# A change to a kernel

A Trainium2 kernel in raw Bass. Each change is traced through the code before it is run; then its result is given, and at the end why.

## The inputs

From the reference program:

~~~python
D_MODEL = 1024
BATCH = 1
SEQ = 256
DEPTH = 2
GRID_W = 64
CTX_LEN = 256
EPS = 1e-6
NEG_INF = -1e30
ROPE_THETA = 10000.0
Q_BLOCK = 128
DA_HEADS = 4
DA_HEAD_DIM = 64
DA_QK_WIDTH = DA_HEADS * 2 * DA_HEAD_DIM
DA_V_WIDTH = DA_HEADS * 2 * DA_HEAD_DIM
ROPE_AXIS = DA_HEAD_DIM // 2
ROPE_HALF = ROPE_AXIS // 2
SG_CHUNK = 128
SG_GROUPS = 4
SG_WIDTH = 512
SG_GROUP_DIM = SG_WIDTH // SG_GROUPS
NA_HEADS = 8
NA_HEAD_DIM = 64
NA_WIDTH = NA_HEADS * NA_HEAD_DIM
NA_ROWS_MAX = 8
NA_COLS = 16
N_BRANCH = 3
BRANCH_WIDTH = 512
OFF_KA = 0
OFF_VA = OFF_KA + DA_QK_WIDTH
OFF_KC = OFF_VA + DA_V_WIDTH
OFF_VC = OFF_KC + NA_WIDTH
KV_COLS = OFF_VC + NA_WIDTH
OFF_QA = KV_COLS
OFF_QC = OFF_QA + DA_QK_WIDTH
OFF_ZB = OFF_QC + NA_WIDTH
OFF_GATE = OFF_ZB + 2 * SG_WIDTH
IN_COLS = OFF_GATE + N_BRANCH * D_MODEL
N_GROUPS = 4
EXPERTS_PER_GROUP = 8
N_EXPERTS = N_GROUPS * EXPERTS_PER_GROUP
TOP_K = 2
D_EXPERT = 512
MOE_BLOCK = 128
DEPTH_2 = 1
BRANCH_WIDTH_2 = D_MODEL // 2
def setup_inputs(seed=0):
    out = dict(first_inputs(seed))
    for name, value in second_inputs(seed + 1).items():
        if name != "x":
            out[name + "_2"] = value
    return out
def setup_inputs(seed=0):
    import zlib
    import numpy as np
    out = dict(_drawn_inputs(seed))
    spreads = {}
    factors = {'g_norm_mix': 3.59,
     'da_lambda': 3.603,
     'da_subln_g': 14.854,
     'sg_ln_g': 5.183,
     'sg_ln_b': 7.244,
     'sg_b': 5.221,
     'na_rpb': 8.0,
     'moe_b_group': 29.186,
     'moe_b_router': 18.612,
     'b_alpha_2': 2.969,
     'gla_norm_g_2': 6.129,
     'b_gate_2': 8.0,
     'post_mix_g_2': 3.427,
     'pre_ffn_g_2': 3.37,
     'post_ffn_g_2': 17.386,
     'ff_conv_b_2': 4.956,
     'g_norm_ffn': 4.681}
    for name, (base, spread) in spreads.items():
        noise = np.random.default_rng([zlib.crc32(name.encode()), seed]).standard_normal(out[name].shape)
        drawn = base * np.exp(spread * noise) if base else spread * noise
        out[name] = jnp.asarray(drawn.astype(out[name].dtype))
    for name, factor in factors.items():
        out[name] = (out[name] * factor).astype(out[name].dtype)
    return out
~~~

## The kernel

This version passes the check below. Parts that the changes do not touch are left out, as marked.

~~~python
import math
from contextlib import ExitStack, contextmanager
import numpy as np
import concourse.bass as bass
from concourse import mybir
F32 = mybir.dt.float32
I32 = mybir.dt.int32
ALU = mybir.AluOpType
ACT = mybir.ActivationFunctionType
X = mybir.AxisListType.X
P = 128
D = 1024
KD = D // P
SEQ, CTX = 256, 256
NT = (SEQ + CTX) // P
DEPTH = 2
GRID_W, NA_COLS, NA_ROWS = 64, 16, 8
# ... lines 18 to 21 left out
N_EXP, N_GRP, PER_GRP = 32, 4, 8
D_EXP = 512
CAP = P // 2
COLS = 512
SLOT = 4096
NSLOT = 4
HOMES = 4
NOLIMIT = 1 << 20
N_BLK = (SEQ + CTX) // CAP
HALF = D // 2
D_HALF = D_EXP // 2
MOE_AHEAD = 8
KEPT_EXP = 2
PIECES = 4
N_BR = 3
# ... lines 37 to 39 left out
D_FF = 2816
FF_TILES = D_FF // P
UP_CHUNKS = FF_TILES // 2
DOWN_K = 4
DOWN_CHUNKS = -(-FF_TILES // DOWN_K)
def shape_constants():
    at, parts = {}, []
    def put(name, a):
        a = np.asarray(a, np.float32)
        full = np.zeros((P, a.shape[1]), np.float32)
        full[: a.shape[0]] = a
        at[name] = (sum(p.shape[1] for p in parts), a.shape[1])
# ... lines 52 to 71 left out
    first = np.concatenate(parts, axis=1)
# ... lines 73 to 90 left out
        self.full = ctx.enter_context(nc.semaphore(name + "_full"))
        self.free = ctx.enter_context(nc.semaphore(name + "_free"))
        self.fills = 0
        self.reads = 0
        self.seen = 0
    def fill(self):
        self.fills = self.fills + 1
        return 1
# ... lines 99 to 106 left out
        self.sem = ctx.enter_context(nc.semaphore(name))
        self.n = 0
        self.taken = {}
    def up(self, by=1):
        self.n = self.n + by
        return by
# ... lines 113 to 115 left out
class Turns:
    def __init__(self, *counted):
        self.counted = [(o, which, value_of(o, which), per) for o, which, per in counted]
    def turn(self, i):
        for o, which, base, per in self.counted:
            if which == "fills":
                o.fills = base + i * per
            elif which == "reads":
                o.reads = base + i * per
            elif which == "seen":
                o.seen = base + i * per
            else:
                o.n = base + i * per
    def done(self, n):
# ... lines 130 to 139 left out
ADA_CHUNKS = 6 * D // COLS
ADA_FIRST = 2 * D // COLS
ADA_BLOCKS = COLS // P
ADA_KINDS = 6 - 2
MOD_COLS = 6 * KD + KD
ADA_ROPE = (7, 4)
MERGE_TILES = KD + 4
MERGE_UNITS = D // P
SLOT_TILES = SLOT // P
# ... lines 149 to 156 stand in the diff
    return own + [("next", l, j) for j in range(ADA_FIRST) if l < DEPTH - 1]
def ring_order():
    placed = []
    p, q, r = 1, 0, 2
    def turn(chunks, slots):
        placed.extend((c, slots[i % len(slots)]) for i, c in enumerate(chunks))
    def dense(l, names, slots):
        turn([("in", l, n) for n in names], slots)
    for l in range(DEPTH):
        if l == 0:
            turn([("ada", l, j) for j in range(ADA_FIRST)], (r, SUMS))
        ada = late_chunks(l)
        dense(l, ("U", "V", "VA"), (p, q, r))
        if l == 0:
            turn(ada[:2], (SUMS,))
            dense(l, ("KA",), (p,))
            turn(ada[2:3], (SUMS,))
            dense(l, ("QA",), (q,))
            turn(ada[3:6], (SUMS, r, SUMS))
# ... lines 176 to 190 stand in the diff
        sums = [("sums", l, 0)]
        turn(sums, (SUMS,))
        b, a, c = [[("merge", l, MERGE_CHUNKS * i + j) for j in range(MERGE_CHUNKS)] for i in range(N_BR)]
        turn(b + a[:1] + [("bias", l, 0)] + a[1:], (r, q, p, r, q, p, r))
# ... lines 195 to 207 left out
def ring_turns():
    at, loads, before = {}, [0] * (NSLOT + HOMES), {}
    latest = [None] * (NSLOT + HOMES)
    for c, s in ring_order():
        before[c], latest[s] = latest[s], c
        at[c] = (s, loads[s])
        if c[0] != "sums":
            loads[s] += 1
# ... lines 216 to 221 stand in the diff
    ctx = ExitStack()
    with ctx:
        emit(nc, ctx, t, out)
def emit(nc, ctx, t, out):
    def tiles(l):
        return NT if l < DEPTH - 1 else SEQ // P
# ... lines 228 to 235 left out
    def count(name):
        return Count(nc, ctx, name)
    ring = [sb(f"ring{i}", [P, SLOT]) for i in range(NSLOT)]
    ring_loaded = [sem(f"ring_loaded{i}") for i in range(NSLOT + HOMES)]
    h = sb("h", [P, NT, D])
    xT = sb("xT", [P, KD, NT * P])
    heads = sb("heads", [P, 8192])
    values = sb("values", [P, 4096])
    branches = sb("branches", [P, 6144])
    work = sb("work", [P, 6144])
    tmp = sb("tmp", [P, 512])
# ... lines 247 to 258 left out
    def col(name, l=None):
# ... lines 260 to 271 left out
    qaT, kaT, qcT, kcT = [heads[:, 2048 * i:2048 * (i + 1)].rearrange("p (f n) -> p f n", f=4) for i in range(4)]
    gt1b, a2b, sh2b, gt2b = [heads[:, 2048 * i:2048 * (i + 1)].rearrange("p (s n) -> p s n", s=2) for i in range(4)]
    xhat = values[:, :].rearrange("p (t n) -> p t n", t=NT)
    va, vc = [values[:, 2048 * i:2048 * (i + 1)].rearrange("p (t n) -> p t n", t=NT) for i in range(2)]
    turned_k, turned_q = [values[:, 2048 + 1024 * i:3072 + 1024 * i].rearrange("p (f n) -> p f n", f=4) for i in range(2)]
# ... lines 277 to 293 left out
    gate_s = work[:, 0:1024].rearrange("p (b n) -> p b n", b=2)
# ... lines 295 to 313 left out
    x2T = xT[:, 0:4, :].rearrange("p k n -> p (k n)").rearrange("p (k n) -> p k n", k=KD)
    spare = xT[:, 4:8, :].rearrange("p k n -> p (k n)")
# ... lines 316 to 348 left out
    mix_g, ffn_g = heads[:, 5632:6656], heads[:, 6656:7680]
# ... lines 350 to 355 stand in the diff
    up_rows = work[:, 2560:3072].rearrange("p (f n) -> p f n", f=2)
    x_sums = spare.rearrange("p (m k n) -> p m k n", m=4, k=KD // 2)
    w_sums = [[a.rearrange("p (k n) -> p k n", k=KD // 2) for a in quarters] for quarters in (
        [branches[:, 1024 * m:1024 * (m + 1)] for m in range(4)],
        [branches[:, 4096:5120], branches[:, 5120:6144], values[:, 2048:3072], values[:, 3072:4096]])]
# ... lines 361 to 377 left out
    half_gate = stat[:, 164:164 + N_BR * MERGE_UNITS]
# ... lines 379 to 381 left out
    for l in range(DEPTH):
        nt = tiles(l)
        at, r = nt * N_EXP, {}
# ... lines 385 to 391 left out
        at = 1504
# ... lines 393 to 403 left out
    A = [Bank(nc, ctx, f"act_bank{i}") for i in range(2)]
    S = [Bank(nc, ctx, f"score_bank{i}") for i in range(2)]
    V = [Bank(nc, ctx, f"vec_bank{i}") for i in range(4)]
# ... lines 407 to 426 left out
    modrow_stored = sem("modrow_stored")
# ... lines 428 to 433 left out
    merge_done = count("merge_done")
# ... lines 435 to 463 left out
    x_summed, w_summed, w_differed = count("x_summed"), count("w_summed"), count("w_differed")
# ... lines 465 to 476 stand in the diff
    def in_loaded(l, name):
        s, n = AT["in", l, name]
        return ring_loaded[s], 16 * (n + 1)
    def token_quarter(row, col):
# ... lines 481 to 494 left out
    def at_bank(b):
        return (b.full, b.fills)
    def let_go(b):
        return (b.free, b.fills)
# ... lines 499 to 502 left out
    def added(l, i, d):
        if i == 0:
            return mark["product_free", l, i, d]
        return merge_done.sem, (N_BR - 1) * MERGE_UNITS * l + MERGE_UNITS * (i - 1) + d + 1
# ... lines 507 to 515 left out
    def _(pe):
        def slot_of(c):
            s, n = AT[c]
            pe.wait_ge(ring_loaded[s], 16 * (n + 1))
            return ring[s]
        def used(c, b):
            mark[("used",) + c] = at_bank(b)
# ... lines 523 to 525 left out
        def ada_part(j, b):
# ... lines 527 to 529 left out
            for k in range(KD):
# ... lines 531 to 535 left out
                if k == (KD // 2 if j == 0 else 0):
                    pe.wait_ge(ring_loaded[s], 16 * (n + 1))
# ... lines 538 to 642 left out
        def columns_chunk(c, n, behind_first=None):
# ... lines 644 to 659 left out
        def seven_chunk(l, name, by_rows=False):
            one, six, seven, five = A[0], V[1], V[2], V[3]
            n0 = summed_before(l, name)
            def product(m, b, w, x, first=True):
                pe.wait_ge(b.free, b.fills)
                for a in range(2):
                    for k in range(KD // 2):
                        c = slice(a * P, (a + 1) * P)
                        left, right = (x[:, k, c], w[:, k, :]) if by_rows else (w[:, k, c], x[:, k, :])
                        mm = pe.matmul(b.t[:, a * SEQ:(a + 1) * SEQ], left, right, start=(first and a == 0 and k == 0),
                                       stop=(a == 1 and k == KD // 2 - 1), skip_group_check=True)
                mm.then_inc(b.full, b.fill())
                mark["in7", l, name, m], mark["in7_free", l, name, m] = at_bank(b), let_go(b)
            t1, t2, t3, t4 = [token_sums[:, m] for m in range(4)]
            slot_of(("in", l, name))
            product(1, one, in_quarter(l, name, 0, 0), token_quarter(0, 0))
            pe.wait_ge(tokens_summed.sem, 4 * (l + 1))
            pe.wait_ge(slot_begun.sem, n0 + 2)
            product(5, five, in_quarter(l, name, 1, 0), t1)
            pe.wait_ge(slot_ended.sem, n0 + 1)
            product(6, six, in_quarter(l, name, 0, 0), t2)
            product(7, seven, seven_third, t3)
            product(2, one, in_quarter(l, name, 0, 1), token_quarter(1, 0), False)
            product(4, seven, in_quarter(l, name, 1, 1), t4, False)
            pe.wait_ge(slot_ended.sem, n0 + 2)
# ... lines 685 to 703 left out
                        mark["added", l, tile, g] = let_go(V[g])
        def projections(l):
# ... lines 706 to 751 left out
            def turn_yb(tiles_):
                for tile in tiles_:
                    pe.wait_ge(*mark["yb", l, tile])
                    turn_rows(yb, tile, S)
                    mark["yb_turned", l, tile] = let_go(S[tile % 2])
            def chunk(name, behind_first=None):
                if name in SEVENS[l]:
                    seven_chunk(l, name, name[0] == "V")
                elif name[0] == "V":
                    rows_chunk(("in", l, name))
                else:
                    columns_chunk(("in", l, name), (NT if name[0] == "K" else nt) * P, behind_first)
                    mark["columns", l, name] = [let_go(A[0]), let_go(A[1])]
            wa = slot_of(("in", l, "VA"))
            for tile in range(NT):
# ... lines 767 to 771 left out
                if l == 1 and tile == NT - 1:
                    turn_yb(range(nt))
                rows_group(b, wa, tile, KD // 2, KD)
                if tile == 1:
# ... lines 776 to 785 stand in the diff
        def merge_tile(l, i, t):
            c = ("merge", l, MERGE_CHUNKS * i + t // SLOT_TILES)
            if t % SLOT_TILES == 0:
                slot_of(c)
            c0 = t % SLOT_TILES * P
            return ring[AT[c][0]][:, c0:c0 + P]
        def merge_gate(l, i, d, g, xs, k0, k1):
# ... lines 793 to 818 left out
        def merge_between(l, i, item, per, g, y, xs=xT, ys=ysT):
# ... lines 820 to 886 left out
        def neighbourhood(l):
            pairs = [(tile, f) for tile in range(tiles(l)) for f in range(4)]
            parts = 2 * len(pairs) // MERGE_UNITS
            def scores(i):
# ... lines 891 to 894 left out
                for m in range(2):
                    r = 64 * m
                    pe.matmul(V[m].t[:, 0:len(kt) * P], qcT[r:r + 64, f, tile * P:(tile + 1) * P],
                              kcT[r:r + 64, f, kt[0] * P:NT * P], start=True, stop=True).then_inc(V[m].full, V[m].fill())
# ... lines 899 to 911 left out
            def value(i):
# ... lines 913 to 919 left out
                for j, k in enumerate(kt):
                    for m in range(2):
                        c0 = (2 * f + m) * 64
# ... lines 923 to 936 left out
                value(i)
# ... lines 938 to 951 stand in the diff
            b = V[2 + (tile % 2 if l < DEPTH else c)]
# ... lines 953 to 955 left out
            for k in range(k0, k1):
                if (tile, c, k) == (0, 0, KD - 1):
                    pe.wait_ge(*added(l, N_BR - 1, MERGE_UNITS - 1))
# ... lines 959 to 963 left out
                mark["summed", l, tile, c] = at_bank(b)
# ... lines 965 to 1074 left out
        def expert(l, q, loaded, gathers, first=False):
# ... lines 1076 to 1118 left out
            def turn(i, first):
                for q in range(MOE_AHEAD):
                    expert(l, q, lambda r: loads(q, r, i), gathers_of(l, q + 1) + MOE_AHEAD // 2 * i, first and q == 0)
# ... lines 1122 to 1373 left out
            def fill(i):
                if i % 2 == 0:
                    merge_gate(2, 0, i // 2, S[1], x2T, 0, KD)
                else:
                    merge_product(2, 0, i // 2, S[1], ys2T, 0, 4)
# ... lines 1379 to 1398 left out
                def product(m, b, w, x, first=True):
                    pe.wait_ge(b.free, b.fills)
                    for f in range(2):
                        for k in range(KD // 2):
                            mm = pe.matmul(b.t[:, f * P:(f + 1) * P], w[:, k, f * P:(f + 1) * P], x[:, k, :],
                                           start=(first and f == 0 and k == 0), stop=(f == 1 and k == KD // 2 - 1),
                                           skip_group_check=True)
                    mm.then_inc(b.full, b.fill())
                    mark["ff", i, m], mark["ff_free", i, m] = at_bank(b), let_go(b)
# ... lines 1408 to 1434 left out
                    mark["summed", 3, tile, half] = at_bank(b)
# ... lines 1436 to 1445 left out
                mark["used", "down", 2, c] = (down_used.sem, down_used.n)
# ... lines 1447 to 1481 left out
    def _(act):
        def evacuate(b, dst, func=ACT.Copy, n=512, shape=None, **kw):
# ... lines 1484 to 1491 left out
        def half_tanh(l, i, d, gate, emptied):
            n = tiles(l) * P
            b = mark["gate_bank", l, i, d]
            act.wait_ge(*mark["gate", l, i, d])
            if emptied is not None:
                act.wait_ge(*added(l, *emptied))
            kw = {}
            if l == DEPTH:
                q = BRANCH_ORDER[i] * MERGE_UNITS + d
                kw["bias"] = half_gate[:, q:q + 1]
            nc.scalar.activation(gate[:, 0:n], b.t[:, 0:n], ACT.Tanh, scale=0.5, **kw).then_inc(b.free, 1)
# ... lines 1503 to 1506 left out
        def added_squares(l, tile, junk):
            for g in range(2):
                half = slice(g * COLS, (g + 1) * COLS)
                act.wait_ge(*mark["added", l, tile, g])
# ... lines 1511 to 1517 left out
        def modulation():
# ... lines 1519 to 1521 left out
            for j in range(ADA_FIRST):
# ... lines 1523 to 1525 left out
                nc.scalar.activation(ada_parts[:, j * COLS:(j + 1) * COLS], b.t[:, :], ACT.Copy).then_inc(b.free, 1)
# ... lines 1527 to 1534 left out
        def norm_tile(l, tile):
# ... lines 1536 to 1543 left out
            for f in range(4):
                ins = nc.scalar.activation(xT[:, f, c], b.t[:, f * P:(f + 1) * P], ACT.Identity, scale=mod_a[:, f, s:s + 1],
                                           bias=mod_b[:, f, s:s + 1])
# ... lines 1547 to 1549 left out
        def turned(br, nt, scale=None):
            for tile in nt:
                dst = ysT[:, br, :, tile * P:(tile + 1) * P]
                if scale is None:
                    evacuate(S[tile % 2], dst, shape=4)
                else:
                    evacuate(A[tile % 2], dst, ACT.Identity, shape=4, scale=scale)
        def columns_chunk(dst, n, scale, behind_first=None):
            for f in range(4):
                evacuate(A[f % 2], dst[:, f, 0:n], n=n, scale=scale)
                if f == 0 and behind_first is not None:
                    behind_first()
        def seven_chunk(l, name, dst, scale=1.0):
            b = A[0]
            half = b.t[:, :].rearrange("p (a n) -> p a n", a=2)
            act.wait_ge(*mark["in7", l, name, 1])
            nc.scalar.activation(seven_kept, half, ACT.Copy, scale=scale).then_inc(b.free, b.read())
            act.wait_ge(*mark["in7", l, name, 2])
            nc.scalar.activation(dst, half, ACT.Copy, scale=scale).then_inc(b.free, b.read())
        def rotary_seven(l, name, dst, turned_):
            seven_chunk(l, name, dst[:, 0:2, 0:SEQ])
            act.wait_ge(A[0].free, A[0].reads)
            act.wait_ge(*mark["in7_free", l, name, 4])
# ... lines 1573 to 1579 stand in the diff
                nc.scalar.activation(dst[:, f, 0:n], b.t[:, 0:n], ACT.Copy, scale=scale)
# ... lines 1581 to 1588 stand in the diff
                if part_ == 0:
                    if tile >= 2:
# ... lines 1591 to 1617 left out
            for tile in range(NT):
                if nt < NT and nt <= tile + 1 and tile + 2 < NT:
                    norm_tile(l, tile + 2)
                if l == 1 and tile == NT - 1:
                    turned(1, range(nt))
                value_rows(tile)
            if "KA" in SEVENS[l]:
# ... lines 1625 to 1647 stand in the diff
        def differential(l):
            items = [(tile, hd) for tile in range(tiles(l)) for hd in range(4)]
# ... lines 1650 to 1671 left out
            nc.scalar.activation(mod_turned[0:n, :], A[0].t[0:n, 0:P], ACT.Copy).then_inc(A[0].free, A[0].read())
            resume("neighbourhood", l)
        def neighbourhood(l):
            pairs = [(tile, f) for tile in range(tiles(l)) for f in range(4)]
            parts = 2 * len(pairs) // MERGE_UNITS
            def exps(i):
                tile, f = pairs[i]
                n = n_keys(tile)
                for m in range(2):
                    q = 2 * (i % 2) + m
                    if i >= 2:
                        act.wait_ge(*mark["turned", l, i - 2, m])
# ... lines 1684 to 1691 left out
            def out(tile):
                b = V[2 + tile % 2]
                act.wait_ge(*mark["o_full", l, tile])
                nc.scalar.activation(ysT[:, 2, :, tile * P:(tile + 1) * P], b.t[:, :].rearrange("p (a n) -> p a n", a=4),
                                     ACT.Copy).then_inc(b.free, 1)
            exps(0)
            for i in range(len(pairs)):
# ... lines 1699 to 1706 left out
                    evacuate(A[m], mixT[:, m, 0:kt, :], n=kt * P, shape=kt)
                if i == 0:
# ... lines 1709 to 1718 stand in the diff
            before = h_done_mix(l) - OUT_CHUNKS * nt
            def half_squares(tile, c):
                act.wait_ge(h_done.sem, before + nt * c + tile + 1)
# ... lines 1722 to 1744 left out
        def expert(b, first=False, last=False):
# ... lines 1746 to 1767 left out
            def turn(first, last):
                for q in range(MOE_AHEAD):
                    if last and q == MOE_AHEAD - 1:
                        first_result()
                    expert(q % 2, first and q == 0, last and q == MOE_AHEAD - 1)
# ... lines 1773 to 1940 left out
                half_squares(V[2 + c].t[:, :], tile, c, 0.5, *mark["summed", 2, tile, c])
# ... lines 1942 to 1949 left out
                half_squares((V[2:], S)[1 - tile][c].t[:, :], tile, c, 1.0, *mark["summed", 3, tile, c])
    @block.vector
    def _(dve):
# ... lines 1953 to 1963 left out
        def gated_sum(l, i, d, gate):
            n = tiles(l) * P
            acc = merged[l][:, d, 0:n]
            b = mark["product_bank", l, i, d]
            dve.wait_ge(*mark["product", l, i, d])
            dve.wait_ge(*mark["gate_free", l, i, d])
            STT(out=acc if i == 0 else gate[:, 0:n], in0=gate[:, 0:n], scalar=1.0, in1=b.t[:, 0:n], op0=ALU.add,
                op1=ALU.mult).then_inc(b.free, 1)
            if i >= 1:
                dve.wait_ge(*mark["product_free", l, i, d])
                TT(acc, acc, gate[:, 0:n], ALU.add).then_inc(merge_done.sem, merge_done.up())
        TT, TS, STT = nc.vector.tensor_tensor, nc.vector.tensor_scalar, nc.vector.scalar_tensor_tensor
# ... lines 1976 to 2013 left out
        def ada_block(c, q, ns):
# ... lines 2015 to 2017 left out
            if q == 0:
                dve.wait_ge(ring_loaded[AT[c][0]], 16 * (AT[c][1] + 1))
# ... lines 2020 to 2032 left out
            if q == ADA_BLOCKS - 1:
                ins.then_inc(ada_used.sem, ada_used.up())
                mark[("used",) + c] = (ada_used.sem, ada_used.n)
# ... lines 2036 to 2048 left out
        def projections(l):
# ... lines 2050 to 2068 left out
            blocks = [(c, q) for c in late_chunks(l) for q in range(ADA_BLOCKS)]
            def ada_blocks(n):
                for c, q in blocks[:n]:
                    ada_block(c, q, streams(l))
                del blocks[:n]
# ... lines 2074 to 2081 left out
            def sum_tokens():
# ... lines 2083 to 2087 left out
                t1, t2, t3, t4 = [token_sums[:, m] for m in range(4)]
                step(TT(t1, token_quarter(0, 1), token_quarter(0, 0), ALU.subtract))
# ... lines 2090 to 2096 stand in the diff
            def first_slot(name):
                at = SEVEN_ORDER.index((l, name))
                dve.wait_ge(*in_loaded(l, name))
                if at:
                    dve.wait_ge(*mark[("in7",) + SEVEN_ORDER[at - 1] + (7,)])
                a11, a21, a22 = [in_quarter(l, name, r, c) for r, c in ((0, 0), (1, 0), (1, 1))]
                summed(slot_begun, seven_third, a11, a21, ALU.subtract)
                summed(slot_begun, a21, a21, a22, ALU.add)
            def second_slot(name):
                dve.wait_ge(*mark["in7", l, name, 1])
                a11, s1 = in_quarter(l, name, 0, 0), in_quarter(l, name, 1, 0)
                summed(slot_ended, a11, s1, a11, ALU.subtract)
            def last_slot(name):
                dve.wait_ge(*mark["in7", l, name, 2])
                a12, s2 = in_quarter(l, name, 0, 1), in_quarter(l, name, 0, 0)
                summed(slot_ended, a12, a12, s2, ALU.subtract)
            def add_bank(name, m, b, dst, before, scale):
                dve.wait_ge(*mark["in7", l, name, m])
                src = b.t[:, :].rearrange("p (a n) -> p a n", a=2)
                STT(out=dst, in0=src, scalar=scale, in1=before, op0=ALU.mult, op1=ALU.add).then_inc(b.free, 1)
# ... lines 2117 to 2120 left out
            def six_and_seven(name):
                dst, scale = dsts[name]
                six, seven, five = V[1:]
                d22 = quarter_of(name, dst, 1, 1)
                dve.wait_ge(*mark["in7_free", l, name, 1])
                add_bank(name, 6, six, seven_two, seven_kept, scale)
                dve.wait_ge(*mark["in7_free", l, name, 6])
                add_bank(name, 7, seven, d22, seven_two, scale)
                dve.wait_ge(*mark["in7_free", l, name, 7])
                add_bank(name, 5, five, d22, d22, scale)
            def three_and_four(name):
                dst, scale = dsts[name]
                _, seven, five = V[1:]
                add_bank(name, 4, seven, quarter_of(name, dst, 1, 0), seven_two, scale)
                add_bank(name, 3, five, quarter_of(name, dst, 0, 1), seven_two, scale)
            if l == 0:
# ... lines 2137 to 2160 left out
                for tile in range(2, nt):
                    gated(tile - 1)
                    normed(tile)
# ... lines 2164 to 2170 stand in the diff
                norm_tile(l, 0)
                rows_ready(1)
# ... lines 2173 to 2180 left out
                normed(1)
                norm_tile(l, 3)
# ... lines 2183 to 2198 stand in the diff
            wide = [P, 4, SEQ]
            for x, turned_ in ((kaT[:, :, 0:SEQ], turned_k), (qaT[:, :, 0:SEQ], turned_q)):
                TT(turned_, turned_, C("sin_axial").unsqueeze(1).to_broadcast(wide), ALU.mult)
# ... lines 2202 to 2239 stand in the diff
            resume("projected", l)
        def n_keys(tile):
            return NT * P if tile < 2 else CTX
        def negmax(dst, src):
            nc.vector.tensor_reduce(dst, src, X, ALU.max, negate=True).then_inc(neg_max_done.sem, neg_max_done.up())
# ... lines 2245 to 2286 left out
        def neighbourhood(l):
# ... lines 2288 to 2290 left out
            bias = ring[bias_slot][:, 0:4096].rearrange("p (h t n) -> p h t n", h=8, t=2)
# ... lines 2292 to 2318 left out
            dve.wait_ge(ring_loaded[bias_slot], 16 * (bias_turn + 1))
# ... lines 2320 to 2322 left out
            shares(0)
            for i in range(len(pairs)):
# ... lines 2325 to 2337 stand in the diff
            half = slice(c * COLS, (c + 1) * COLS)
            q = part[:, tile % 2, :]
# ... lines 2340 to 2363 left out
        def route(l):
            nt = tiles(l)
            at = [nt * N_EXP]
# ... lines 2367 to 2370 left out
            def one(n):
# ... lines 2372 to 2413 left out
            TT(r_e2[l], r["m2"], r["m1"], ALU.subtract).then_inc(route_exp_in.sem, route_exp_in.up())
# ... lines 2415 to 2603 left out
        def root_mean(t0=0, t1=2):
# ... lines 2605 to 2614 left out
                    dve.wait_ge(*mark["added", DEPTH - 1, tile, c])
# ... lines 2616 to 2741 left out
        def rope2(parts):
            for x, i in parts:
# ... lines 2744 to 2751 left out
                TT(v, v, turned_, ALU.add).then_inc(d_rope_done.sem, d_rope_done.up())
# ... lines 2753 to 2777 left out
        def dilated():
            items = [(tile, hd) for tile in range(2) for hd in range(4)]
            scale = P ** -0.5
# ... lines 2781 to 2800 left out
            scored(0)
            for i in range(len(items)):
# ... lines 2803 to 2808 stand in the diff
            r = rstd[:, q:q + 1]
            dve.wait_ge(sq_done.sem, sq_done.take("dve"))
# ... lines 2811 to 2817 left out
        def add_normed(tile, banks, gain, scale, between=None):
# ... lines 2819 to 2830 left out
        def mixed_norm():
# ... lines 2832 to 2839 left out
            for tile in range(2):
                add_normed(tile, V[2:], mix_g, 0.5, (lambda: turned_mixed(0)) if tile else None)
                square_sum(tile, 2 + tile, lambda c: None)
                for c, done in enumerate((xhat_half, xhat_done)):
                    half = slice(c * COLS, (c + 1) * COLS)
                    TS(x2hat[:, tile, half], h[:, tile, half], rstd[:, 2 + tile:3 + tile], None, ALU.mult)\
                        .then_inc(done.sem, done.up())
            turned_mixed(1)
        def feed_forward():
            taps = col("ff_conv_w")
            def sum_tokens():
                for tile in range(2):
                    dve.wait_ge(*mark["mixed_gone", tile])
                t1, t2, t3, t4 = [x_sums[:, m] for m in range(4)]
                step(TT(t1, x_quarter(0, 1), x_quarter(0, 0), ALU.subtract))
                TT(t3, x_quarter(1, 1), x_quarter(0, 1), ALU.subtract)
                step(TT(t2, x_quarter(1, 1), t1, ALU.subtract))
                TT(t4, x_quarter(1, 0), t2, ALU.subtract).then_inc(x_summed.sem, x_summed.up(4))
            def first_weights(i):
# ... lines 2859 to 2862 left out
                TT(s1, up_quarter(i, 1, 0), up_quarter(i, 1, 1), ALU.add).then_inc(w_summed.sem, w_summed.up())
                TT(s3, up_quarter(i, 0, 0), up_quarter(i, 1, 0), ALU.subtract).then_inc(w_differed.sem, w_differed.up())
            def last_weights(i):
                s1, s2, _, s4 = w_sums[i % 2]
                dve.wait_ge(w_summed.sem, w_summed.n)
                TT(s2, s1, up_quarter(i, 0, 0), ALU.subtract).then_inc(w_summed.sem, w_summed.up())
                dve.wait_ge(w_summed.sem, w_summed.n)
                TT(s4, up_quarter(i, 0, 1), s2, ALU.subtract).then_inc(w_summed.sem, w_summed.up())
# ... lines 2871 to 2880 left out
            def hide(i):
                for f in range(2):
                    dve.wait_ge(gelu_done.sem, 2 * i + f + 1)
                    dst = hidden[:, 2 * i + f, :]
                    if i == 0:
                        dve.wait_ge(*mark["ff", i, 1, f])
                        TT(dst, conved[:, f, :], V[f].t[:, 0:SEQ], ALU.mult).then_inc(V[f].free, 1)
# ... lines 2888 to 3076 left out
        for dst, name in ((mix_g, "post_mix_g"), (ffn_g, "post_ffn_g")):
# ... lines 3078 to 3236 left out
    at, parts = {}, []
    def put(name, v):
        at[name] = (sum(p.shape[1] for p in parts), v.shape[1])
# ... lines 3240 to 3268 left out
    blocks = [w[:, COLS * i:COLS * (i + 1)] for i in range(8)]
    for n in ("KA", "QA"):
        i = W_IN_BLOCKS.index(n)
        blocks[i] = rotary_columns(blocks[i])
    return chunks(np.concatenate(blocks, axis=1))
# ... lines 3274 to 3279 left out
    col = np.arange(GRID_W)
# ... lines 3281 to 3285 left out
    full = padded[:, dr[:, None, :, None], dc[None, :, None, :]].reshape(rpb.shape[0], SEQ, SEQ)
# ... lines 3287 to 3295 left out
    turned = w.reshape(DEPTH, D, ADA_CHUNKS, ADA_BLOCKS, P).transpose(0, 2, 4, 3, 1).reshape(DEPTH, ADA_CHUNKS, P, SLOT)
# ... lines 3297 to 3307 left out
    up = np.stack([a["w_ff_gate_2"][0], a["w_ff_up_2"][0]])
    m["w_up"] = up.reshape(2, KD, P, UP_CHUNKS, 2 * P).transpose(3, 2, 1, 0, 4).reshape(UP_CHUNKS, P, SLOT)
    down = by_partition(np.pad(a["w_ff_down_2"][0], ((0, DOWN_CHUNKS * DOWN_K * P - D_FF), (0, 0))))
# ... lines 3311 to 3344 left out
~~~

## The check

Each version is built for the chip and then run in the instruction-level simulator with its race detector on. The run must end, and the outputs must be finite and agree with the reference within bounds. A version can fail by a data race, a semaphore race, a deadlock, NaN or inf, wrong values, a read of memory that it has not written, or a refusal by the build. The simulator fills memory that was never written with NaN and refuses most reads of bytes that still belong to an earlier tile.

## Change 1, to the kernel above

~~~diff
--- before.py
+++ after.py
@@ -149,8 +149,9 @@
 MERGE_CHUNKS = MERGE_UNITS * MERGE_TILES // SLOT_TILES
 BRANCH_ORDER = (1, 0, 2)
 SUMS = 3
-SEVENS = {0: ("VC", "QC"), 1: ("KA", "KC", "VC")}
+SEVENS = {0: (), 1: ("KA", "KC", "VC")}
 SEVEN_ORDER = [(l, name) for l in SEVENS for name in SEVENS[l]]
+PAIRED = (0, 1, 2)
 OUT_CHUNKS = D // COLS
 def late_chunks(l):
     own = [("ada", l, j) for j in range(ADA_FIRST, ADA_CHUNKS)]
@@ -176,15 +177,16 @@
             dense(l, ("KC",), (p,))
             turn(ada[6:8], (r, SUMS))
             dense(l, ("VC",), (q,))
-            turn(ada[8:10], (r, SUMS))
+            turn(ada[8:], (r, SUMS))
             dense(l, ("QC",), (p,))
-            turn(ada[10:], (r, SUMS))
         else:
             turn(ada[:1], (SUMS,))
-            dense(l, ("KA", "QA", "KC"), (p, q, r))
-            turn(ada[1:3], (SUMS,))
+            dense(l, ("KA", "QA"), (p, q))
+            turn(ada[1:2], (SUMS,))
+            dense(l, ("KC",), (r,))
+            turn(ada[2:4], (SUMS,))
             dense(l, ("VC",), (p,))
-            turn(ada[3:5], (SUMS,))
+            turn(ada[4:5], (SUMS,))
             dense(l, ("QC",), (q,))
             turn(ada[5:], (SUMS,))
             p, q = q, p
@@ -216,6 +218,8 @@
     return at, before
 MERGE2_BETWEEN = [(0, d) for d in range(MERGE_UNITS // 2)]
 MERGE2_AFTER = [(i, d) for i in range(N_BR) for d in range(MERGE_UNITS) if (i, d) not in MERGE2_BETWEEN]
+MERGED_LAST = [[(2, d) for d in range(MERGE_UNITS)]] * DEPTH + [MERGE2_AFTER]
+PAIRS = [(l, i, d) for l in PAIRED for i, d in MERGED_LAST[l] if d % 2 == 0]
 ORDER = [c for c, s in ring_order() if c[0] != "sums"]
 AT, BEFORE = ring_turns()
 def program(nc, t, out):
@@ -350,6 +354,13 @@
     gate_in = work[:, 0:2 * (SEQ + 2)].rearrange("p (b n) -> p b n", b=2)
     conved = work[:, 1024:1536].rearrange("p (b n) -> p b n", b=2)
     first_kept, two_sum, three_sum = [work[:, 1536 + 256 * i:1792 + 256 * i].rearrange("p (f n) -> p f n", f=2) for i in range(3)]
+    gate_tokens = [[work[:, 4096:5120], work[:, 5120:6144], values[:, 0:1024], values[:, 1024:2048]],
+                   [work[:, 4096 + 512 * m:4608 + 512 * m] for m in range(4)],
+                   [spare[:, 512 * m:512 * (m + 1)] for m in range(4)]]
+    gate_tokens = [[a.rearrange("p (k n) -> p k n", k=KD // 2) for a in sums] for sums in gate_tokens]
+    pair_gates = work[:, 0:2048].rearrange("p (b n) -> p b n", b=4)
+    pair_kept, pair_two = work[:, 2048:2304], work[:, 2304:2560]
+    pair_third = [a.rearrange("p (k n) -> p k n", k=KD // 2) for a in (tmp[:, :], tmp[:, :], work[:, 4608:5120])]
     seven_kept, seven_two = [work[:, 4096 + 512 * i:4608 + 512 * i].rearrange("p (a n) -> p a n", a=2) for i in range(2)]
     seven_third = work[:, 5120:6144].rearrange("p (k n) -> p k n", k=KD // 2)
     token_sums = work[:, 0:4096].rearrange("p (m k n) -> p m k n", m=4, k=KD // 2)
@@ -465,12 +476,27 @@
     hidden_done = count("hidden_done")
     tokens_summed, rotated = count("tokens_summed"), count("rotated")
     slot_begun, slot_ended = count("slot_begun"), count("slot_ended")
+    gate_summed, pair_begun, pair_ended, gate_open = count("gate_summed"), count("pair_begun"), count("pair_ended"), count("gate_open")
     x_done = count("x_done")
     dve_step = count("dve_step")
     out_stored = sem("out_stored")
     names = ("list", "weights", "rows", "pe", "act", "dve", "index", "gate", "sent", "passed")
     xb = [{n: sem(f"further_{n}{l}") for n in names} for l in range(DEPTH)]
     mark = {}
+    def pair_quarter(l, i, d, row, col):
+        t0 = MERGE_TILES * (d + row) + KD // 2 * col
+        c0 = t0 % SLOT_TILES * P
+        w = ring[AT["merge", l, MERGE_CHUNKS * i + t0 // SLOT_TILES][0]]
+        return w[:, c0:c0 + KD // 2 * P].rearrange("p (k n) -> p k n", k=KD // 2)
+    def pair_loaded(l, i, d):
+        first, last = MERGE_TILES * d // SLOT_TILES, (MERGE_TILES * (d + 1) + KD - 1) // SLOT_TILES
+        at = [AT["merge", l, MERGE_CHUNKS * i + c] for c in range(first, last + 1)]
+        return [(ring_loaded[s], 16 * (n + 1)) for s, n in at]
+    def gate_quarter(l, row, col):
+        n = tiles(l) * P // 2
+        return (xT if l < DEPTH else x2T)[:, KD // 2 * row:KD // 2 * (row + 1), n * col:n * (col + 1)]
+    def gate_buffer(l, i, d):
+        return pair_gates[:, 2 * (PAIRS.index((l, i, d - d % 2)) % 2) + d % 2, :]
     def in_quarter(l, name, row, col):
         w = ring[AT["in", l, name][0]][:, :].rearrange("p (k n) -> p k n", k=KD)
         return w[:, KD // 2 * col:KD // 2 * (col + 1), 2 * P * row:2 * P * (row + 1)]
@@ -776,10 +802,10 @@
                     gate_tile(nt - 1)
             used(("in", l, "VA"), A[(NT - 1) % 2])
             chunk("KA")
+            chunk("QA")
             if l == 0:
                 turn_yb(range(2))
-            chunk("QA", (lambda: turn_yb(range(2, nt))) if l == 0 else None)
-            chunk("KC")
+            chunk("KC", (lambda: turn_yb(range(2, nt))) if l == 0 else None)
             chunk("VC")
             chunk("QC")
             count_fills("projected", l)
@@ -938,14 +964,50 @@
             mark["used", "bias", l, 0] = mark["turned", l, 7, 1]
             last = tiles(l) - 1
             mark["attended", l] = mark["o_full", l, last]
+        def pair_of_gates(l, i, d):
+            one, six, seven, five = *A, *S
+            n = tiles(l) * P // 2
+            n0 = 2 * PAIRS.index((l, i, d))
+            def product(m, b, w, x, first=True):
+                pe.wait_ge(b.free, b.fills)
+                for k in range(KD // 2):
+                    mm = pe.matmul(b.t[:, 0:n], w[:, k, :], x[:, k, :], start=(first and k == 0), stop=(k == KD // 2 - 1),
+                                   skip_group_check=True)
+                mm.then_inc(b.full, b.fill())
+                mark["pair", l, i, d, m], mark["pair_free", l, i, d, m] = at_bank(b), let_go(b)
+            def quarter(row, col):
+                return pair_quarter(l, i, d, row, col)
+            t1, t2, t3, t4 = gate_tokens[l]
+            for w in pair_loaded(l, i, d):
+                pe.wait_ge(*w)
+            product(1, one, quarter(0, 0), gate_quarter(l, 0, 0))
+            pe.wait_ge(gate_summed.sem, 4 * (PAIRED.index(l) + 1))
+            pe.wait_ge(pair_begun.sem, n0 + 2)
+            product(5, five, quarter(1, 0), t1)
+            pe.wait_ge(pair_ended.sem, n0 + 1)
+            product(6, six, quarter(0, 0), t2)
+            product(7, seven, pair_third[l], t3)
+            product(2, one, quarter(0, 1), gate_quarter(l, 1, 0), False)
+            product(4, seven, quarter(1, 1), t4, False)
+            pe.wait_ge(pair_ended.sem, n0 + 2)
+            product(3, five, quarter(0, 1), gate_quarter(l, 1, 1), False)
+            for row in range(2):
+                mark["gate_free", l, i, d + row] = gate_open.sem, n0 + 1 + row
+            if d == 2:
+                used(("merge", l, MERGE_CHUNKS * i), five)
         def merge(l, first, xs=xT, ys=ysT):
             count_fills("merge", l)
             for i, d in first:
-                merge_gate(l, i, d, A[d % 2], xs, 0, KD)
+                if l not in PAIRED:
+                    merge_gate(l, i, d, A[d % 2], xs, 0, KD)
+                elif d % 2 == 0:
+                    pair_of_gates(l, i, d)
                 if l < DEPTH and d == 0:
                     for tile in range(tiles(l) - 2, tiles(l)):
                         pe.wait_ge(*mark["o", l, tile])
                 merge_product(l, i, d, V[d % 2], ys, 0, 4)
+                if l in PAIRED and d == 4:
+                    used(("merge", l, MERGE_CHUNKS * i + 1), V[d % 2])
             count_fills("merged", l)
             pe.wait_ge(*added(l, N_BR - 1, MERGE_UNITS - 2))
         def out_product(l, tile, c, k0, k1):
@@ -1573,7 +1635,7 @@
             for to, of in ((0, 32), (32, 0), (64, 96), (96, 64)):
                 ins = nc.scalar.activation(turned_[to:to + 32, :, :], dst[of:of + 32, :, 0:SEQ], ACT.Copy)
             ins.then_inc(rotated.sem, rotated.up())
-        def rotary_chunk(dst, turned_, n, scale, behind_first=None):
+        def rotary_chunk(dst, turned_, n, scale):
             for f in range(4):
                 b = A[f % 2]
                 act.wait_ge(b.full, b.reads + 1)
@@ -1581,8 +1643,6 @@
                 for to, of in ((0, 32), (32, 0), (64, 96), (96, 64)):
                     ins = nc.scalar.activation(turned_[to:to + 32, f, :], b.t[of:of + 32, 0:SEQ], ACT.Copy, scale=scale)
                 ins.then_inc(b.free, b.read())
-                if f == 0 and behind_first is not None:
-                    behind_first()
         def projections(l):
             nt = tiles(l)
             def gated_half(tile, part_):
@@ -1625,23 +1685,20 @@
                 rotary_seven(l, "KA", kaT, turned_k)
             else:
                 rotary_chunk(kaT, turned_k, NT * P, 1.0)
+            rotary_chunk(qaT, turned_q, nt * P, 0.125)
             if l == 0:
                 turned(1, range(2))
-            rotary_chunk(qaT, turned_q, nt * P, 0.125, (lambda: turned(1, range(2, nt))) if l == 0 else None)
             if "KC" in SEVENS[l]:
                 seven_chunk(l, "KC", kcT[:, 0:2, 0:SEQ])
             else:
-                columns_chunk(kcT, NT * P, 1.0)
+                columns_chunk(kcT, NT * P, 1.0, (lambda: turned(1, range(2, nt))) if l == 0 else None)
             act.wait_ge(rope_done.sem, 2 * (l + 1))
             if "VC" in SEVENS[l]:
                 seven_chunk(l, "VC", vc[:, 0:2, 0:SEQ])
             else:
                 for tile in range(NT):
                     evacuate(A[tile % 2], vc[:, tile, :])
-            if "QC" in SEVENS[l]:
-                seven_chunk(l, "QC", qcT[:, 0:2, 0:SEQ], 0.125)
-            else:
-                columns_chunk(qcT, nt * P, 0.125)
+            columns_chunk(qcT, nt * P, 0.125)
             resume("projected", l)
         def n_keys(tile):
             return NT * P if tile < 2 else CTX
@@ -1709,10 +1766,31 @@
                     exps(1)
                 half_tanh_between(l, 1, 2 * i + 1, parts)
             out(tiles(l) - 1)
+        def open_pair(l, i, d, before):
+            n = tiles(l) * P // 2
+            b = A[0]
+            up, down = [gate_buffer(l, i, d + row) for row in range(2)]
+            kw = [{}, {}]
+            if l == DEPTH:
+                kw = [{"bias": half_gate[:, q:q + 1]} for q in range(BRANCH_ORDER[i] * MERGE_UNITS + d, BRANCH_ORDER[i] * MERGE_UNITS + d + 2)]
+            act.wait_ge(*mark["pair", l, i, d, 1])
+            nc.scalar.activation(pair_kept[:, 0:n], b.t[:, 0:n], ACT.Copy).then_inc(b.free, 1)
+            act.wait_ge(*mark["pair", l, i, d, 2])
+            if before is not None:
+                act.wait_ge(*added(l, *before))
+            nc.scalar.activation(up[:, 0:n], b.t[:, 0:n], ACT.Tanh, scale=0.5, **kw[0]).then_inc(b.free, 1)
+            act.wait_ge(*mark["pair_free", l, i, d, 4])
+            nc.scalar.activation(down[:, 0:2 * n], down[:, 0:2 * n], ACT.Tanh, scale=0.5, **kw[1])
+            act.wait_ge(*mark["pair_free", l, i, d, 3])
+            nc.scalar.activation(up[:, n:2 * n], up[:, n:2 * n], ACT.Tanh, scale=0.5, **kw[0])\
+                .then_inc(gate_open.sem, gate_open.up(2))
         def merge(l, first):
             resume("merge", l)
             for j, (i, d) in enumerate(first):
-                half_tanh(l, i, d, gate_s[:, j % 2, :], first[j - 2] if j >= 2 else None)
+                if l not in PAIRED:
+                    half_tanh(l, i, d, gate_s[:, j % 2, :], first[j - 2] if j >= 2 else None)
+                elif d % 2 == 0:
+                    open_pair(l, i, d, first[j - 3] if j >= 3 else None)
             resume("merged", l)
         def second_norm(l):
             nt = tiles(l)
@@ -2090,7 +2168,7 @@
                 TT(t3, token_quarter(1, 1), token_quarter(0, 1), ALU.subtract)
                 step(TT(t2, token_quarter(1, 1), t1, ALU.subtract))
                 TT(t4, token_quarter(1, 0), t2, ALU.subtract).then_inc(tokens_summed.sem, tokens_summed.up(4))
-            dsts = {"KA": (kaT, 1.0), "KC": (kcT, 1.0), "VC": (vc, 1.0), "QC": (qcT, 0.125)}
+            dsts = {"KA": (kaT, 1.0), "KC": (kcT, 1.0), "VC": (vc, 1.0)}
             def summed(done, out_, a, b, op):
                 TT(out_, a, b, op).then_inc(done.sem, done.up())
                 dve.wait_ge(done.sem, done.n)
@@ -2164,7 +2242,6 @@
                     ada_blocks(2)
                 gated(nt - 1)
                 ada_blocks(ADA_ROPE[l] * ADA_BLOCKS - 6)
-                sum_tokens()
                 setup_scalars()
             else:
                 rows_ready(0)
@@ -2183,16 +2260,16 @@
                 gated(nt - 1)
                 dve.wait_ge(cond_done.sem, l + 1)
                 first_slot("KA")
-                ada_blocks(2)
+                ada_blocks(4)
                 sum_tokens()
                 second_slot("KA")
-                ada_blocks(2)
+                ada_blocks(4)
                 six_and_seven("KA")
                 first_slot("KC")
                 last_slot("KA")
-                ada_blocks(2)
+                ada_blocks(4)
                 three_and_four("KA")
-                ada_blocks(ADA_ROPE[l] * ADA_BLOCKS - 6)
+                ada_blocks(4)
                 second_slot("KC")
             for w in ([(rotated.sem, 1)] if "KA" in SEVENS[l] else mark["columns", l, "KA"]) + mark["columns", l, "QA"]:
                 dve.wait_ge(*w)
@@ -2202,38 +2279,17 @@
                 step(TT(x, x, C("cos_axial").unsqueeze(1).to_broadcast(wide), ALU.mult))
                 TT(x, x, turned_, ALU.add).then_inc(rope_done.sem, rope_done.up())
             dve.wait_ge(rope_done.sem, rope_done.n)
-            if l == 0:
-                ada_blocks(8)
-                first_slot("VC")
-                ada_blocks(1)
-                second_slot("VC")
-                ada_blocks(2)
-                six_and_seven("VC")
-                first_slot("QC")
-                ada_blocks(1)
-                last_slot("VC")
-                ada_blocks(2)
-                three_and_four("VC")
-                second_slot("QC")
-                ada_blocks(2)
-                six_and_seven("QC")
-                ada_blocks(2)
-                last_slot("QC")
-                ada_blocks(len(blocks))
-                three_and_four("QC")
-            else:
-                ada_blocks(1)
+            if l > 0:
                 six_and_seven("KC")
                 first_slot("VC")
-                ada_blocks(2)
                 last_slot("KC")
-                ada_blocks(2)
+                ada_blocks(4)
                 three_and_four("KC")
                 second_slot("VC")
                 ada_blocks(4)
                 six_and_seven("VC")
+                last_slot("VC")
                 ada_blocks(4)
-                last_slot("VC")
                 three_and_four("VC")
             ada_blocks(len(blocks))
             second_scale(l)
@@ -2325,13 +2381,71 @@
                 if i + 1 < len(pairs):
                     scored(i + 1)
                     shares(i + 1)
+                if l in PAIRED and i < 4:
+                    sum_gate_tokens(l, i)
                 d, q = divmod(2 * i + 1, parts)
                 if q == parts - 1:
                     gated_sum(l, 1, d, gate_1)
+        def sum_gate_tokens(l, m):
+            t1, t2, t3, t4 = gate_tokens[l]
+            out_, a, b = ((t1, gate_quarter(l, 0, 1), gate_quarter(l, 0, 0)), (t2, gate_quarter(l, 1, 1), t1),
+                          (t3, gate_quarter(l, 1, 1), gate_quarter(l, 0, 1)), (t4, gate_quarter(l, 1, 0), t2))[m]
+            dve.wait_ge(gate_summed.sem, gate_summed.n)
+            TT(out_, a, b, ALU.subtract).then_inc(gate_summed.sem, gate_summed.up())
+        def summed(done, out_, a, b, op):
+            TT(out_, a, b, op).then_inc(done.sem, done.up())
+            dve.wait_ge(done.sem, done.n)
+        def begin_pair(l, i, d):
+            at = PAIRS.index((l, i, d))
+            for w in pair_loaded(l, i, d):
+                dve.wait_ge(*w)
+            if l < DEPTH and d == 0:
+                dve.wait_ge(modrow_stored, 16 * (l + 1))
+            if at:
+                dve.wait_ge(*mark[("pair",) + PAIRS[at - 1] + (7,)])
+            a11, a21, a22 = [pair_quarter(l, i, d, r, c) for r, c in ((0, 0), (1, 0), (1, 1))]
+            summed(pair_begun, pair_third[l], a11, a21, ALU.subtract)
+            summed(pair_begun, a21, a21, a22, ALU.add)
+        def pair_second(l, i, d):
+            dve.wait_ge(*mark["pair", l, i, d, 1])
+            a11, s1 = pair_quarter(l, i, d, 0, 0), pair_quarter(l, i, d, 1, 0)
+            summed(pair_ended, a11, s1, a11, ALU.subtract)
+        def pair_banks(l, i, d, following):
+            n = tiles(l) * P // 2
+            six, seven, five = A[1], *S
+            up, down = [gate_buffer(l, i, d + row) for row in range(2)]
+            two = pair_two[:, 0:n]
+            def add_bank(m, b, dst, before):
+                dve.wait_ge(*mark["pair", l, i, d, m])
+                TT(dst, b.t[:, 0:n], before, ALU.add).then_inc(b.free, 1)
+            dve.wait_ge(merge_done.sem, merge_done.n)
+            dve.wait_ge(*mark["pair_free", l, i, d, 1])
+            add_bank(6, six, two, pair_kept[:, 0:n])
+            dve.wait_ge(*mark["pair_free", l, i, d, 6])
+            add_bank(7, seven, down[:, n:2 * n], two)
+            dve.wait_ge(*mark["pair_free", l, i, d, 7])
+            add_bank(5, five, down[:, n:2 * n], down[:, n:2 * n])
+            dve.wait_ge(*mark["pair", l, i, d, 2])
+            a12, s2 = pair_quarter(l, i, d, 0, 1), pair_quarter(l, i, d, 0, 0)
+            summed(pair_ended, a12, a12, s2, ALU.subtract)
+            if following is not None:
+                begin_pair(l, *following)
+            add_bank(4, seven, down[:, 0:n], two)
+            add_bank(3, five, up[:, n:2 * n], two)
         def merge(l, first):
             resume("merge", l)
-            for j, (i, d) in enumerate(first):
-                gated_sum(l, i, d, gate_s[:, j % 2, :])
+            if l not in PAIRED:
+                for j, (i, d) in enumerate(first):
+                    gated_sum(l, i, d, gate_s[:, j % 2, :])
+            else:
+                begin_pair(l, *first[0])
+                pair_second(l, *first[0])
+                for j in range(0, len(first), 2):
+                    pair_banks(l, *first[j], first[j + 2] if j + 2 < len(first) else None)
+                    gated_sum(l, *first[j], gate_buffer(l, *first[j]))
+                    if j + 2 < len(first):
+                        pair_second(l, *first[j + 2])
+                    gated_sum(l, *first[j + 1], gate_buffer(l, *first[j + 1]))
             resume("merged", l)
         def mix_out(l, tile, c):
             b = V[2 + tile % 2]
@@ -2803,6 +2917,8 @@
                 if i + 1 < len(items):
                     scored(i + 1)
                 normed(i)
+                if DEPTH in PAIRED and i < 4:
+                    sum_gate_tokens(DEPTH, i)
                 if i % 2:
                     gated_sum(2, 0, i // 2, gate_1)
         def square_sum(tile, q, between):
~~~

### Trace

1. Hunks in order.
 - `SEVENS[0]` becomes `()`. `SEVEN_ORDER` shrinks to three layer-1 names, and `PAIRED` is new.
 - `ring_order` moves the ada, KC and QC loads.
 - `MERGED_LAST` and `PAIRS` are new.
 - Views are added over `work`, `values`, `spare` and `tmp`.
 - Four counts are added: `gate_summed`, `pair_begun`, `pair_ended`, `gate_open`.
 - Helpers are added for quarters of the merge weights.
 - PE: order KA, QA, turn_yb, KC; a new `pair_of_gates` on A and S; new `used` marks.
 - ACT: `rotary_chunk` loses its callback, QC is always plain, `open_pair` is new.
 - DVE: `dsts` loses QC; `sum_tokens()` goes from the l == 0 branch; ada block counts are redistributed; the VC/QC steps of layer 0 go.
 - DVE: `sum_gate_tokens`, `begin_pair`, `pair_second`, `pair_banks` and a new merge loop are added, with a call in `dilated`.

2. Ring order, layer 0. `late_chunks(0)` has 8 + 4 = 12 chunks, so `ada[8:]` is four loads on r, SUMS, r, SUMS, now ahead of QC. Could QC starve behind them? Chunk 9 needs chunk 7 used. DVE reaches chunk 7 after rope, which needs only the KA and QA columns. PE reaches those before QC. No cycle.

3. Ring order, layer 1. DVE takes chunk 0, then chunk 1, before `first_slot("KC")`. The KC load stands behind chunk 1, which needs chunk 0 used; that is done. Chunks 2 and 3 precede the VC load, and `ada_blocks(4)` twice consumes both before rope. This is 16 blocks, as `ADA_ROPE[1] * ADA_BLOCKS` requires. VC in p needs KA used, after `last_slot("KA")`. Chunk 5 follows QC, which needs QA used. No cycle.

4. Weight quarters. `MERGE_TILES` = 12 and `SLOT_TILES` = 32. For d = 0 the tiles are 0..19, chunk 0. For d = 2 they are 24..31 and 36..43, chunks 0 and 1. For d = 4 they are 48..55 and 60..67, chunks 1 and 2. For d = 6 they are 72..91, chunk 2. `pair_loaded` gives the same chunks. Quarters start at multiples of 4 tiles, so none straddles a chunk. Chunk 0 is marked used after the d = 2 pair. Chunk 1 is marked after the product of d = 4, whose own tiles are 56..59. Both close.

5. Arithmetic. S3 = A11 − A21, S1 = A21 + A22, S2 = S1 − A11, S4 = A12 − S2. T1 = B12 − B11, T2 = B22 − T1, T3 = B22 − B12, T4 = B21 − T2. Bank one holds M1 and then M1 + M2. Two = M6 + M1. Down right = two + M7 + M5. Down left = two + (M7 + M4). Up right = two + (M5 + M3). These are the right four quarters. Products 2, 4 and 3 pass `first=False`, so they add onto the bits that the first product in their bank set, as the Trainium skill states in "PSUM — Partial Sum Buffer". No other group opens in those banks between.

6. Overwrites inside a pair. Does S2 destroy A11 before product 1 reads it? `dve.wait_ge(*mark["pair", l, i, d, 1])` closes it. S4 over A12 waits for mark 2. `pair_third` waits for the previous pair's mark 7. `pair_kept` of the next pair follows its product 1. That comes after the earlier product 4, which needed bank seven free, hence after add 7, hence after add 6 read `pair_kept`. Closed.

7. Gate buffers. Pair j = 4 reuses the buffers of pair j = 0, and ACT waits for `added(first[1])`. `gate_open` rises by 2 per pair and the marks are n0 + 1 and n0 + 2, so both are met. On PE, products 0 and 1 precede pair 2, and DVE's `gated_sum` of row 0 precedes `pair_second` of the next pair. No cycle. `gate_summed` rises by 1 four times per layer in 0 and 1, plus four times in `dilated`: totals 4, 8, 12, matching `4 * (PAIRED.index(l) + 1)`.

8. New bytes. Whether work 1024:2560 and 4096:6144 are idle at those moments depends on left-out views; the printed lines do not decide it. For `tmp`, `modrow_stored` is waited at 16 and 32; its stores are left out.

9. Removed blocks and their counts. The l == 0 branch loses `sum_tokens()`. What else counted on it? Its last line is `.then_inc(tokens_summed.sem, tokens_summed.up(4))`. No other printed line raises that semaphore. Formerly layer 0 gave 4 and layer 1 gave 8. Now layer 0 has no seven chunk and gives nothing. Layer 1 calls `sum_tokens()` once, between `ada_blocks(4)` and `second_slot("KA")`, so the total becomes 4.

10. The waiter is PE's `seven_chunk`, untouched by the diff: `pe.wait_ge(tokens_summed.sem, 4 * (l + 1))`. Its first call is now (1, "KA"), with the bound 4 * 2 = 8. The value stops at 4. Could the left-out part of the l == 0 branch hold another call? The removed line was the layer's call, and two calls per layer would not match 4 per layer. The bound is absolute in l, so nothing rescales it.

11. Follow the stall. PE has issued product 1 of KA and stands before product 5. DVE passes mark 1 in `second_slot("KA")`, takes the ada blocks, then in `six_and_seven` waits for mark 6, which PE never reaches. ACT waits for mark 2. All three stop. By contrast `slot_begun` reaches 2 for KA; if `summed_before`, left out, follows the new `SEVEN_ORDER`, n0 is 0 and that wait passes.

12. Weighing. The token-sum wait cannot be met on any schedule, and it falls at layer 1's first seven chunk. Ahead of it lie layer 0 and the opening of layer 1; layer 0's new pair path closes on the printed lines apart from unseen overlaps in `work` and the left-out stores behind `modrow_stored`. The forecast is a hang: PE waits for 8 on a semaphore that ends at 4.

Verdict before the run: it deadlocks (chance of passing: 4 in 100).

### Result

The version deadlocked.

~~~text
DeadlockException: Deadlock detected!
simulate(): machine quiescent with 9 timeline(s) still parked — deadlock:
  The program has branches, so an instruction said to be still to come may never run.
  Core 0: PE is stuck at I-3671 (EventSemaphore, just before kernel.py:695): tokens_summed (Sem219) is 4 and must be >= 8. Everything found on this core that adds to it has run; DVE I-12647 (TensorTensor, kernel.py:2170) is the last in program order.
  Core 0: PL is stuck at I-15337 (TensorTensor, kernel.py:3079): pow_in (Sem152) is 22 and must be >= 23. DVE I-12860 (TensorScalarPtr, kernel.py:2328) would add 1, but comes 150 instructions after I-12658, where DVE is stuck; 12 more instructions would add to it.
  Core 0: SP is stuck at I-16152 (DMACopy, kernel.py:3236): ada_used (Sem141) is 14 and must be >= 15. DVE I-16945 (ISA, kernel.py:2107) would add 1, but comes 18 instructions after I-12658, where DVE is stuck; 5 more instructions would add to it.
  Core 0: DVE is stuck at I-12658 (TensorScalarPtr, kernel.py:2194): vec_bank1_full (Sem118) is 50 and must be >= 51. PE I-3689 (Matmult, kernel.py:695) would add 1, but comes 17 instructions after I-3671, where PE is stuck; 58 more instructions would add to it.
  Core 0: ACT is stuck at I-9713 (Activation, kernel.py:1630): act_bank0_full (Sem108) is 94 and must be >= 95.
~~~

## Trying a fix

Steps 9 to 11 found it: PE at I-3671 needs `tokens_summed` >= 8 and it ends at 4. Emptying `SEVENS[0]` removed one addition but left PE's bound absolute in `l`. The bound can count layers with sevens; restoring the unused layer-0 sums would undo part of the change.

~~~diff
--- before.py
+++ after.py
@@ -700,5 +700,5 @@
             slot_of(("in", l, name))
             product(1, one, in_quarter(l, name, 0, 0), token_quarter(0, 0))
-            pe.wait_ge(tokens_summed.sem, 4 * (l + 1))
+            pe.wait_ge(tokens_summed.sem, 4 * sum(1 for m in range(l + 1) if SEVENS[m]))
             pe.wait_ge(slot_begun.sem, n0 + 2)
             product(5, five, in_quarter(l, name, 1, 0), t1)
~~~

The bound becomes 4 at layer 1, exactly what the only `sum_tokens()` call supplies, and it still covers all four sums before product 5. The other parked engines wait behind PE. The other printed counts agree: `rotated` at 1 and `gate_summed` at 4, 8, 12. The risk is what the hang hid: `work` views with left-out neighbours in the later pair merges, and the value slots of layer 1. A pass is more likely than not. Chance of passing: 77 in 100.

The patched version passed the check.

The run confirms that the layer-1 hang is gone and that no fault hidden behind it shows; the patched version was not run on a chip. The patch cures the fault and gives up nothing: the wait still covers all four sums, and the pair path stays. One phrase is false: "Emptying `SEVENS[0]` removed one addition". The deleted `sum_tokens()` call in the `l == 0` branch removed it, and it was worth 4.

## Why change 1 failed

A wait for at least a count above the sum of all its increments never ends. The rule follows from the code, and the first run confirms it. Before the change, the `sum_tokens()` call in layer 0's branch supplied the first 4 and layer 1's call the second, so the bound of 8 was reached. A chip would hang too by the same arithmetic; not run there.

The trace in hindsight. Steps 9 to 11 decided it, with the right cause and the right three stalls. One phrase in step 9 is false: "layer 1 gave 8". Layer 1 gave 4, for a total of 8. Step 8 (overlaps in `work`, stores behind `modrow_stored`) and the `summed_before` remark in step 11 rested on left-out lines. The patched version keeps all of that and changes one bound, so for the simulator those doubts are settled; for a chip they are not run.

To carry over. When a change removes a layer's call that raises a cumulative semaphore, recount every wait on that semaphore against the increments that remain, above all an untouched one whose bound is computed from the layer number.
